# A change to a kernel

A Trainium2 kernel in raw Bass. Each change is traced through the code before it is run; then its result is given, and at the end why.

## The inputs

From the reference program:

~~~python
D_MODEL = 1024
BATCH = 1
SEQ = 512
DEPTH = 1
CONV_W = D_MODEL // 2
N_HEADS = 8
HEAD_DIM = (D_MODEL - CONV_W) // N_HEADS
ATTN_W = N_HEADS * HEAD_DIM
IN_COLS = 3 * CONV_W + 3 * ATTN_W
CONV_K = 3
D_FF = 2816
PLE_DIM = 256
DILATED_PAIRS = ((128, 1), (512, 4), (2048, 16))
BLOCK = 128
EPS = 1e-6
MIX_WIDTH = D_MODEL
A_HEADS = 4
A_DV = MIX_WIDTH // 2 // A_HEADS
A_DK = A_DV // 2
B_HEADS = 4
B_DV = MIX_WIDTH // 2 // B_HEADS
B_DK = B_DV // 2
A_QK = A_HEADS * A_DK
A_V = A_HEADS * A_DV
B_QK = B_HEADS * B_DK
B_V = B_HEADS * B_DV
GLA_RANK = 16
GLA_GATE_TEMP = 16.0
CONV_W_2 = 3
CHUNK = 64
IN_WIDTHS = (2 * A_QK, A_V, A_V, 4 * A_HEADS, B_QK, B_QK, B_V, B_V, 2 * GLA_RANK)
IN_COLS_2 = 2 * A_QK + A_V + A_V + 4 * A_HEADS + B_QK + B_QK + B_V + B_V + 2 * GLA_RANK
_drawn_inputs = setup_inputs
def setup_inputs(seed=0):
    out = dict(first_inputs(seed))
    for name, value in second_inputs(seed + 1).items():
        if name != "x":
            out[name + "_2"] = value
    return out
def setup_inputs(seed=0):
    import zlib
    import numpy as np
    out = dict(_drawn_inputs(seed))
    spreads = {}
    factors = {'conv_b': 7.12,
     'ffn_conv_b': 8.0,
     'g_ple': 6.096,
     'mlstm_conv_b_2': 4.954,
     'mlstm_norm_2': 3.201,
     'gla_b_2': 34.865,
     'ffn_conv_b_2': 6.084,
     'gla_norm_2': 5.644}
    for name, (base, spread) in spreads.items():
        noise = np.random.default_rng([zlib.crc32(name.encode()), seed]).standard_normal(out[name].shape)
        drawn = base * np.exp(spread * noise) if base else spread * noise
        out[name] = __import__('jax').numpy.asarray(drawn.astype(out[name].dtype))
    for name, factor in factors.items():
        out[name] = (out[name] * factor).astype(out[name].dtype)
    return out
~~~

## The kernel

This version passes the check below. Parts that the changes do not touch are left out, as marked.

~~~python
from contextlib import ExitStack
import concourse.bass as bass
from concourse import mybir
F32 = mybir.dt.float32
F32R = mybir.dt.float32r
ALU = mybir.AluOpType
ACT = mybir.ActivationFunctionType
P = 128
T = 512
NT = T // P
D = 1024
DK = D // P
DFF = 2816
FC = DFF // P
CW = 512
CK = CW // P
H1 = 8
HD = 64
H2 = 4
DV = 128
UW = 8 * P
NS = 6
# ... lines 23 to 37 left out
NPRM = _param_columns()
class Stage:
    def __init__(self, sem, base):
        self.sem = sem
        self.base = base
UNITS = {}
# ... lines 44 to 49 left out
        UNITS[name] = (at, n)
# ... lines 51 to 55 left out
WB = 4
def tokens(j, n=1):
    return slice(j * P, (j + n) * P)
def build(nc, dram, out):
    ctx = ExitStack()
    with ctx:
        base = [(nc.sbuf_base + 63) // 64 * 64]
        def put(name, shape, dt, at=None):
            size = 4
            for s in shape[1:]:
                size *= s
            if at is None:
                at = base[0]
                base[0] += (size + 31) // 32 * 32
            return nc.alloc_sbuf_tensor_at(name, shape, dt, offset=at)
        KB = 1024
        X = put("X", [P, DK, T], F32)
        S_at = base[0]
# ... lines 74 to 76 left out
        AH = put("AH", [P, DK, T], F32R)
        AL = put("AL", [P, DK, T], F32R)
        WL_at = base[0]
        RAW = put("RAW", [P, NS, UW], F32)
        WL = put("WL", [P, NS, UW], F32R, WL_at)
        WH = put("WH", [P, NS, UW], F32R)
        TMP_at = base[0]
        TMP = put("TMP", [P, 4, T], F32)
        PAD = put("PAD", [P, 2, T + 2], F32)
        ACC = put("ACC", [P, T], F32)
# ... lines 87 to 89 left out
        CST = put("CST", [P, 3, P], F32)
        COL = put("COL", [P, 256], F32)
        VA_at = base[0]
        VA = put("VA", [P, NT, H2, DV + 1], F32)
        STK = put("STK", [P, T], F32)
        SEL = put("SEL", [P, 8 * P], F32)
        NEG = put("NEG", [P, 2, P], F32)
        assert base[0] <= nc.sbuf_usable_end, (base[0], nc.sbuf_usable_end)
        IDENT, INVD, BONE = (CST[:, i, :] for i in range(3))
        YH = put("YH", [P, DK, T], F32R, S_at)
        YL = put("YL", [P, DK, T], F32R, S_at + 16 * KB)
        YC = put("YC", [P, CK, T], F32, S_at + 8 * KB)
        QT = put("QT", [P, CK, T], F32, S_at + 32 * KB)
        KT = put("KT", [P, CK, T], F32, S_at + 40 * KB)
# ... lines 104 to 111 stand in the diff
        PIN = put("PIN", [P, 2, T], F32, TMP_at)
        PH = put("PH", [P, 2, T], F32R, TMP_at + 4 * KB)
        PL = put("PL", [P, 2, T], F32R, TMP_at)
        SG = put("SG", [P, DK, T], F32, S_at + 32 * KB)
        PP = put("PP", [P, DK, T], F32, S_at + 48 * KB)
        GH = put("GH", [P, DK, T], F32R, S_at)
        GL = put("GL", [P, DK, T], F32R, S_at + 16 * KB)
        R = S_at + 32 * KB
        VB = put("VB", [P, NT, CW], F32, R)
        YB = put("YB", [P, H2, T], F32, R + 8 * KB)
# ... lines 122 to 138 left out
        PS = ctx.enter_context(nc.psum_tensor("PS", [P, 8, T], F32))
        CUMP = PS[:, 2:4, :]
        pb = [PS[:, i, :] for i in range(8)]
        def sem(name):
            return ctx.enter_context(nc.semaphore(name))
        def prm(name, i=0, rows=slice(0, P)):
            return PRM[rows, PCOLS[name] + i:PCOLS[name] + i + 1]
# ... lines 146 to 150 left out
        def ge(eng, s, v, more=0):
            if isinstance(s, Stage):
                s, more = s.sem, more + s.base
            eng.wait_ge(s, v + more)
# ... lines 155 to 166 left out
        EPS_C, EPS64_C, ONE_C = prm("eps", 0), prm("eps", 1), prm("eps", 2)
        s_raw = [sem(f"s_raw{i}") for i in range(NS)]
        s_hi = sem("s_hi")
        s_split = sem("s_split")
        s_used = sem("s_used")
# ... lines 172 to 174 left out
        s_bt = sem("s_bt")
# ... lines 176 to 178 left out
        s_ac = sem("s_ac")
# ... lines 180 to 184 left out
        s_x = stages("x", ("ffn", "ple", "mix2", "ffn2", "fpost"), DK)
        s_gh, s_gl = stages("gh", SPLIT, DK), stages("gl", SPLIT, DK)
        s_sq, s_acc = stages("sq", ALL, DK), stages("acc", ALL, DK)
        s_ms, s_sd, s_rs = stages("ms", ALL, 1), stages("sd", ALL, 1), stages("rs", ALL, 1)
        s_z, s_zsq, s_hms, s_hsd, s_qk = (sem(f"s_{w}") for w in ("z", "zsq", "hms", "hsd", "qk"))
        s_v, s_rc, s_rcd = sem("s_v"), sem("s_rc"), sem("s_rcd")
        s_cuf, s_cx, s_c0, s_yc, s_ycsq, s_ycacc, s_ycms, s_ycsd, s_yn, s_yl = (
            sem(f"s_{w}") for w in ("cuf", "cx", "c0", "yc", "ycsq", "ycacc", "ycms", "ycsd", "yn", "yl"))
        s_s, s_sc, s_nm, s_e, s_pt, s_ptc, s_pv, s_ya, s_yss, s_yan, s_yt, s_yh = (
            sem(f"s_{w}") for w in ("s", "sc", "nm", "e", "pt", "ptc", "pv", "ya", "yss", "yan", "yt", "yh"))
        s_ynh = sem("s_ynh")
        FS = {"ffn": {}, "ffn2": {}}
        for w in ("pad", "t1", "ta", "t3", "act", "up", "h", "sh", "sl"):
            s_chunk = sem(f"s_ffn_{w}")
            FS["ffn"][w], FS["ffn2"][w] = Stage(s_chunk, 0), Stage(s_chunk, FC)
        s_pin, s_ph, s_pl, s_pgt, s_sg, s_pm, s_ppj, s_pp = (
            sem(f"s_{w}") for w in ("pin", "ph", "pl", "pgt", "sg", "pm", "ppj", "pp"))
        s_gr = sem("s_gr")
        s_gx = sem("s_gx")
        s_gm = sem("s_gm")
        s_kqc, s_xgc = sem("s_kqc"), sem("s_xgc")
# ... lines 206 to 211 stand in the diff
        TBANK = (7, 0, 1, 7, 0, 1, 7, 4)
        s_mn = sem("s_mn")
        OWN = 3
        PBANK = (2, 3, 7, 1)
        s_mix, s_mix2, s_bcc = sem("s_mix"), sem("s_mix2"), sem("s_bcc")
# ... lines 217 to 221 left out
        s_apad, s_a1, s_a3, s_aqk, s_br, s_va, s_zero = (
            sem(f"s_{w}") for w in ("apad", "a1", "a3", "aqk", "br", "va", "zero"))
# ... lines 224 to 227 left out
        def width_of(u):
            for name in ("down", "down2"):
                first = UNITS[name][0]
# ... lines 231 to 234 left out
        def _(sp):
            def load_x(k):
                sp.dma_start(X[:, k:k + 2, :], dram["x"][:, k:k + 2, :]).then_inc(s_xin[k // 2], 16)
            load_x(0)
            sp.dma_start(PRM[:], dram["params"]).then_inc(s_prm, 16)
            for u in range(NU):
                slot, width = u % NS, width_of(u)
                if u >= NS:
                    sp.wait_ge(s_used, u - NS + 1)
# ... lines 244 to 248 left out
                if u == 3:
                    sp.dma_start(BT[:], dram["bias"]).then_inc(s_bt, 16)
            for k in range(DK):
                ge(sp, s_x["fpost"], k + 1)
                sp.dma_start(out[:, k, :], X[:, k, :]).then_inc(s_out, 16)
            sp.wait_ge(s_out, 16 * DK)
        @block.gpsimd
        def _(pool):
            def split(u):
                slot, width = u % NS, width_of(u)
                if u >= NS:
                    pool.wait_ge(s_used, u - NS + 1)
                pool.wait_ge(s_raw[slot], 16 * (u // NS + 1))
                nc.gpsimd.tensor_scalar(WH[:, slot, 0:width], RAW[:, slot, 0:width], 1.0, 1.0, ALU.mult, ALU.mult
                                        ).then_inc(s_hi, 1)
                pool.wait_ge(s_hi, u + 1)
                nc.gpsimd.tensor_tensor(WL[:, slot, 0:width], RAW[:, slot, 0:width],
                                        WH[:, slot, 0:width].bitcast(F32), ALU.subtract).then_inc(s_split, 1)
# ... lines 267 to 278 stand in the diff
                r = BSS[:, NT * h:NT * h + NT].rearrange("p (i o) -> p i o", o=1).to_broadcast([P, NT, DV])
                nc.gpsimd.tensor_tensor(y, y, r, ALU.mult).then_inc(s_ybr, 1)
            split_range(UNITS["br"][0] + 2, UNITS["wo2"][0] + NS)
            for m in range(H2):
                pool.wait_ge(s_y2h, m + 1)
                nc.gpsimd.tensor_tensor(YL[:, H2 + m, :], BR[:, m, :], YH[:, H2 + m, :].bitcast(F32),
                                        ALU.subtract).then_inc(s_y2p, 1)
            split_range(UNITS["wo2"][0] + NS, UNITS["ffn2"][0] + NS)
            def over_rms(n, mix, done, tiles):
                ge(pool, s_rs[n], 1)
# ... lines 289 to 294 left out
        def _(pe):
            def mm3(o, lh, ll, rh, rl, start, stop):
                nc.tensor.matmul(o, lh, rh, start=start, stop=False)
                nc.tensor.matmul(o, lh, rl, start=False, stop=False)
                return nc.tensor.matmul(o, ll, rh, start=False, stop=stop)
            def ready(u):
                pe.wait_ge(s_split, u + 1)
# ... lines 302 to 310 left out
            def col_unit(u, o, hi, lo, each=None):
                return col_tiles(u, range(DK), range(DK), o, hi, lo, each)
            def side_by_side(u0, banks, hi, lo, each, before):
                for n in range(len(banks)):
                    ready(u0 + n)
                for k in range(DK):
                    if k in before:
                        before[k]()
                    ge(pe, each, k + 1)
                    for n, b in enumerate(banks):
                        s = (u0 + n) % NS
                        ins = mm3(pb[b], WH[:, s, tokens(k)], WL[:, s, tokens(k)], hi[:, k, :], lo[:, k, :],
                                  k == 0, k == DK - 1)
                        if k == DK - 1:
                            ins.then_inc(s_used, 1)
# ... lines 326 to 352 left out
            for u in range(8):
                ready(u0 + u)
                if u >= 2:
                    pe.wait_ge(s_z, u - 1)
                col_unit(u0 + u, pb[u % 2], AH, AL, s_gl["mix"] if u == 0 else None).then_inc(s_used, 1)
# ... lines 358 to 361 left out
            for n in range(4):
                u = UNITS["v"][0] + n
                ready(u)
                if n == 0:
                    ge(pe, s_sd["mix"], 1)
                    pe.wait_ge(s_rcd, 1)
# ... lines 368 to 441 stand in the diff
                    for w, s in enumerate((S["pad"], S["up"])):
                        u = u0 + 2 * c + w
                        ready(u)
                        wait(pe, s, 0, 1, c - FB + 1)
                        col_unit(u, pb[2 * (c % FB) + w], AH, AL, each).then_inc(s_used, 1)
                        if each is not None and w == 0:
                            statistic(norm)
                if f == "ffn2":
                    pe.wait_ge(s_mix, DK)
                    side_by_side(u0, range(4), AH, AL, s_gl[norm], {DK - 1: lambda: statistic(norm)})
                else:
                    ge(pe, s_x["ffn"], DK - 2)
                    chunk(0, s_gl[norm])
                    chunk(1)
                for c in range(2, FC):
                    chunk(c)
                u0 = UNITS[down][0]
                def down_tile(m):
                    k0 = 0
                    wait(pe, free, 0, 1, m - 1)
                    for q, nt in enumerate(DOWN_TILES):
                        u = u0 + 4 * m + q
                        ready(u)
                        if q == 3 and m == 0:
                            ge(pe, S["sl"], FC)
# ... lines 467 to 487 left out
            for m in range(DK):
# ... lines 489 to 494 left out
                col_unit(u, pb[m % 2], AH, AL, s_gl["ple"] if m == 0 else None).then_inc(s_used, 1)
            def key_query_unit(name, n, bank):
                u = UNITS[name][0] + n
                ready(u)
                col_unit(u, pb[bank], GH, GL).then_inc(s_used, 1)
# ... lines 500 to 514 left out
            col_unit(u, pb[1], GH, GL, s_gl["mix2"]).then_inc(s_used, 1)
# ... lines 516 to 613 left out
            def lstm_scores(n):
                h, j = divmod(n, NT)
                hp, ht = (h % 2) * HD, h // 2
# ... lines 617 to 623 left out
            def lstm_mix(n):
# ... lines 625 to 629 left out
                for d in range(2):
                    pe.wait_ge(s_sw, 2 * n + d + 1)
                    tiles = range(j, NT) if d == 0 else range(0, j + 1)
                    for i in tiles:
                        m = NT * d + i
                        first = j == (0 if d == 0 else i) and m % 3 == 0
# ... lines 636 to 638 left out
            def output_gate(n):
# ... lines 640 to 647 left out
                ks = (range(0, 3), range(3, 6), range(6, 8))[third]
# ... lines 649 to 702 left out
            for m in range(WB, DK):
                ready(u0 + m)
                pe.wait_ge(s_mix, m - WB + 1)
                col_unit(u0 + m, pb[m % WB], YH, YL).then_inc(s_used, 1)
# ... lines 707 to 711 left out
        def _(act):
            n_ac = [0]
            def link(ins):
                n_ac[0] += 1
                ins.then_inc(s_ac, 1)
                act.wait_ge(s_ac, n_ac[0])
            A = nc.scalar.activation
            def norm_tile(n, gain, i, per, j, hi, x=None, split=True):
                src = at(X, i, j, per) if x is None else x
                if split:
                    wait(act, s_x[n], i, per, j + 1)
                    A(at(hi, i, j, per), src, ACT.Copy, scale=prm_at(gain, 0, i, per, j)).then_inc(s_gh[n].sem, 1)
                wait(act, s_acc[n], i, per, j - 1)
                A(SQ[:, j % 2, :], src, ACT.Square).then_inc(s_sq[n].sem, 1)
            def norm_root(n, bank=6):
                ge(act, s_ms[n], 1)
                A(RS[:], pb[bank], ACT.Sqrt, bias=EPS_C).then_inc(s_sd[n].sem, 1)
            act.wait_ge(s_prm, 16)
            for k in range(DK):
                if k % 2 == 0:
                    act.wait_ge(s_xin[k // 2], 16)
                A(AH[:, k, :], X[:, k, :], ACT.Copy, scale=prm("g_mix", k)).then_inc(s_gh["mix"].sem, 1)
                if k >= 2:
                    ge(act, s_acc["mix"], k - 1)
                A(SQ[:, k % 2, :], X[:, k, :], ACT.Square).then_inc(s_sq["mix"].sem, 1)
            norm_root("mix")
            A(RC, pb[7][:, 0:NT], ACT.Sqrt, bias=EPS_C).then_inc(s_rcd, 1)
            def head_root(u):
                act.wait_ge(s_hms, u + 1)
                q = u < CK
                A(SC[:, u % 2, :], pb[2 + u % 2], ACT.Sqrt, bias=EPS64_C if q else EPS_C,
                  scale=1.0 if q else 1.0 / HD).then_inc(s_hsd, 1)
            for u in range(8):
                act.wait_ge(s_z, u + 1)
                if u >= 2:
                    act.wait_ge(s_hms, u - 1)
                A(TMP[:, 2 + u % 2, :], TMP[:, u % 2, :], ACT.Square).then_inc(s_zsq, 1)
                if u >= 1:
                    if u >= 3:
                        act.wait_ge(s_qk, u - 2)
# ... lines 752 to 757 stand in the diff
                A(V[:, t, :], pb[4 + t], ACT.Copy, scale=RC[:, t:t + 1]).then_inc(s_v, 1)
            def conv_first(j):
                act.wait_ge(s_cx, j + 1)
                if j == 0:
                    act.wait_ge(s_qk, 8)
                    act.wait_ge(s_hms, 8)
                if j >= 1:
                    act.wait_ge(s_yc, j)
                A(TMP[:, 2, :], PAD[:, 0, 0:T], ACT.Identity, bias=prm("cb", j), scale=prm("cw", j)
                  ).then_inc(s_c0, 1)
            def conv_square(j):
                act.wait_ge(s_yc, j + 1)
                if j == 0:
                    ge(act, s_ms["mix"], 1)
                if j >= 2:
# ... lines 773 to 809 stand in the diff
                A(YH[:, CK + b, :], pb[4 + b], ACT.Copy, scale=prm("g_oa", b)).then_inc(s_yh, 1)
            def x_tiles(n, gain, hi):
                for m in range(DK):
                    norm_tile(n, gain, m // 2, 2, m % 2, hi)
            x_tiles("ffn", "g_ffn", AH)
            def ffn(f, norm, func, down):
                S = FS[f]
                norm_root(norm)
                def chunk(i, j):
                    wait(act, S["pad"], i, 2, j + 1)
                    wait(act, S["h"], i, 2, j - 1)
                    A(TMP[:, j, :], PAD[:, j, 0:T], ACT.Identity, bias=prm_at("fcb" + sfx, 0, i, 2, j),
                      scale=prm_at("fcw" + sfx, 0, i, 2, j)).then_inc(S["t1"].sem, 1)
                    wait(act, S["t3"], i, 2, j + 1)
                    A(TMP[:, j, :], TMP[:, j, :], func).then_inc(S["act"].sem, 1)
                    wait(act, S["h"], i, 2, j + 1)
                    A(at(SH, i, j, 2), TMP[:, 2 + j, :], ACT.Copy).then_inc(S["sh"].sem, 1)
# ... lines 827 to 830 left out
                if f == "ffn":
# ... lines 832 to 834 left out
                    for q in range(2):
                        A(PH[:, q, :], PIN[:, q, :], ACT.Copy).then_inc(s_ph, 1)
# ... lines 837 to 847 left out
            for m in range(DK):
# ... lines 849 to 852 left out
                A(PP[:, m, :], pb[PBANK[m % 4]], ACT.Copy).then_inc(s_pp, 1)
                if m == 3:
                    norm_root("ple")
                    act.dma_start(SEL[64:96, 0:H2 * P], dram["gla_w"]).then_inc(s_sel, 16)
            for m in range(DK + 2):
                if m < DK:
                    act.wait_ge(s_pgt, m + 1)
                    A(SG[:, m, :], TMP[:, m % 2, :], ACT.Sigmoid).then_inc(s_sg, 1)
# ... lines 861 to 863 left out
            A(RC, pb[3][:, 0:NT], ACT.Sqrt, bias=EPS_C).then_inc(s_rcd, 1)
            act.dma_start(LM[:], dram["masks"]).then_inc(s_lm, 16)
            act.dma_start(SEL[0:8, :], dram["selectors"][0:8, :]).then_inc(s_zero, 16)
            act.dma_start(NEG[:], dram["negmask"]).then_inc(s_zero, 16)
            def gate_abs(g):
                act.wait_ge(s_gm, g + 1)
                A(LOGS[g // 2][:, g % 2, :], pb[2 + g % 2], ACT.Abs, bias=prm("glab", g)).then_inc(s_gr, 1)
            def gate_exp(p):
                act.wait_ge(s_gr, 2 * (p + 1))
                A(LOGS[p], LOGS[p], ACT.Exp, scale=-1.0).then_inc(s_gx, 1)
# ... lines 874 to 955 left out
            for t in range(NT):
                A(VA[:, t, :, 0:DV], pb[4 + t].rearrange("p (h c) -> p h c", h=H2), ACT.Copy,
                  scale=RC[:, t:t + 1]).then_inc(s_va, 1)
# ... lines 959 to 988 left out
            for n in range(NT * H2 + 1):
# ... lines 990 to 1013 left out
                if n == 3 * H2 + 1:
# ... lines 1015 to 1018 left out
                    A(MSS[:, 0:3 * NT], MSS[:, 0:3 * NT], ACT.Sqrt, bias=EPS_C, scale=1.0 / DV).then_inc(s_gn, 1)
# ... lines 1020 to 1026 left out
            A(MSS[:, 3 * NT:], MSS[:, 3 * NT:], ACT.Sqrt, bias=EPS_C, scale=1.0 / DV).then_inc(s_gn, 1)
            high_turned(range(3, 4))
            for m in range(DK):
                act.wait_ge(s_used, UNITS["wo2"][0] + m + 1)
                norm_tile("post", None, m // 2, 2, m % 2, None, x=pb[m % WB], split=False)
                A(MIX[:, m, :], pb[m % WB], ACT.Copy, scale=prm("post2", m)).then_inc(s_mix, 1)
# ... lines 1033 to 1037 left out
        def _(dve):
            V_ = nc.vector
            n_vc = [0]
            def link(ins):
                n_vc[0] += 1
                ins.then_inc(s_vc, 1)
                dve.wait_ge(s_vc, n_vc[0])
# ... lines 1045 to 1049 left out
            def add_square(n, i, per, j):
                wait(dve, s_sq[n], i, per, j + 1)
                if i == 0 and j == 0:
                    V_.tensor_copy(ACC[:], SQ[:, 0, :]).then_inc(s_acc[n].sem, 1)
                else:
                    wait(dve, s_acc[n], i, per, j)
                    V_.tensor_tensor(ACC[:], ACC[:], SQ[:, j % 2, :], ALU.add).then_inc(s_acc[n].sem, 1)
            def norm_reciprocal(n, columns=0):
                ge(dve, s_sd[n], 1)
                V_.reciprocal(RS[:], RS[:]).then_inc(s_rs[n].sem, 1)
                ge(dve, s_rs[n], 1)
                if columns:
                    dve.wait_ge(s_rcd, columns)
                    V_.reciprocal(RC, RC).then_inc(s_rc, 1)
# ... lines 1064 to 1070 left out
            def normed(u):
                dve.wait_ge(s_hsd, u + 1)
                r = SC[:, u % 2, :]
                link(V_.reciprocal(r, r))
                V_.scalar_tensor_tensor((QT if u < CK else KT)[:, u % CK, :], TMP[:, u % 2, :],
                                        prm("qg" if u < CK else "kg"), r, ALU.mult, ALU.mult).then_inc(s_qk, 1)
            for u in range(8):
                dve.wait_ge(s_used, gq + u + 1)
                if u >= 2:
                    normed(u - 2)
                    dve.wait_ge(s_qk, u - 1)
                    dve.wait_ge(s_zsq, u - 1)
# ... lines 1083 to 1088 stand in the diff
                V_.tensor_tensor(TMP[:, 0, :], pb[(3 * j) % 2], RS[:], ALU.mult).then_inc(s_cuf, 1)
            def conv_x(j):
                dve.wait_ge(s_used, uc + 3 * j + 2)
                V_.tensor_tensor(TMP[:, 1, :], pb[(3 * j + 1) % 2], RS[:], ALU.mult).then_inc(s_cuf, 1)
                dve.wait_ge(s_cuf, 3 * j + 2)
                V_.tensor_tensor(PAD[:, 0, 2:T + 2], TMP[:, 0, :], TMP[:, 1, :], ALU.mult).then_inc(s_cx, 1)
            def conv_b(j):
                dve.wait_ge(s_c0, j + 1)
                t = TMP[:, 2, :]
                link(V_.scalar_tensor_tensor(t, PAD[:, 0, 1:T + 1], prm("cw", CK + j), t, ALU.mult, ALU.add))
                link(V_.scalar_tensor_tensor(t, PAD[:, 0, 2:T + 2], prm("cw", 2 * CK + j), t, ALU.mult, ALU.add))
                dve.wait_ge(s_used, uc + 3 * j + 3)
                V_.tensor_tensor(t, t, pb[(3 * j + 2) % 2], ALU.mult).then_inc(s_cuf, 1)
                dve.wait_ge(s_cuf, 3 * j + 3)
                V_.tensor_tensor(YC[:, j, :], t, RS[:], ALU.mult).then_inc(s_yc, 1)
            def conv_sum(j):
                dve.wait_ge(s_ycsq, j + 1)
                if j == 0:
                    V_.tensor_copy(ACC[:], SQ[:, 0, :]).then_inc(s_ycacc, 1)
                else:
# ... lines 1109 to 1166 stand in the diff
            add_square("ffn", 3, 2, 1)
            low("ffn", "g_ffn", 3, 2, 1, AH, AL)
            def ffn(f, norm, down):
                S, u0 = FS[f], UNITS[f][0]
                sfx, o = ("", 2) if f == "ffn" else ("2", 1)
                norm_reciprocal(norm)
                def up(i, j):
                    wait(dve, s_used, i, 4, u0 + 2 * j + 2)
                    wait(dve, S["sl"], i, 2, j - 1)
                    V_.tensor_tensor(TMP[:, 2 + j, :], pb[2 * ((2 * i + j) % FB) + 1], RS[:], ALU.mult).then_inc(S["up"].sem, 1)
                def chunk(i, j):
                    wait(dve, s_used, i, 4, u0 + 2 * j + 1)
                    wait(dve, S["t3"], i, 2, j - 1)
                    V_.tensor_tensor(PAD[:, j, o:o + T], pb[2 * ((2 * i + j) % FB)], RS[:], ALU.mult).then_inc(S["pad"].sem, 1)
# ... lines 1181 to 1185 left out
                    V_.scalar_tensor_tensor(t, PAD[:, j, 1:T + 1], prm_at("fcw" + sfx, FC, i, 2, j), t,
                                            ALU.mult, ALU.add).then_inc(S["ta"].sem, 1)
                    wait(dve, S["ta"], i, 2, j + 1)
                    V_.scalar_tensor_tensor(t, PAD[:, j, 2:T + 2], prm_at("fcw" + sfx, 2 * FC, i, 2, j), t,
                                            ALU.mult, ALU.add).then_inc(S["t3"].sem, 1)
# ... lines 1191 to 1197 left out
                    V_.tensor_tensor(at(SL, i, j, 2), TMP[:, 2 + j, :], at(SH, i, j, 2).bitcast(F32),
                                     ALU.subtract).then_inc(S["sl"].sem, 1)
# ... lines 1200 to 1207 left out
                def tile(i, j):
                    if f == "ffn":
                        wait(dve, s_used, i, 8, u0 + 4 * (j + 1))
                        V_.tensor_tensor(at(X, i, j, 2), at(X, i, j, 2), pb[4 + j], ALU.add
                                         ).then_inc(s_x["ple"].sem, 1)
# ... lines 1213 to 1472 left out
            for m in range(DK):
                dve.wait_ge(s_mix, m + 1)
                link(V_.tensor_tensor(MIX[:, m, :], MIX[:, m, :], RS[:], ALU.mult))
                V_.tensor_tensor(X[:, m, :], X[:, m, :], MIX[:, m, :], ALU.add).then_inc(s_x["ffn2"].sem, 1)
# ... lines 1477 to 1484 left out
            for m in range(DK):
# ... lines 1486 to 1489 left out
                V_.tensor_tensor(X[:, m, :], X[:, m, :], MIX2[:, m, :], ALU.add).then_inc(s_x["fpost"].sem, 1)
def _masks(np):
# ... lines 1492 to 1500 left out
    bias = (log[:, None] - slopes[None, :, None] * np.maximum(dist, 0)[:, None]).astype(np.float32)
# ... lines 1502 to 1510 left out
    neg[:, 0] = np.where(r[:, None] <= r[None], 0.0, -1e30)
    neg[:, 1] = np.where(r[:, None] >= r[None], 0.0, -1e30)
    return consts, bias, masks.reshape(P, 7 * HD), sel.reshape(P, 8 * P), neg
def _column_units(np, w):
    k, c = w.shape
# ... lines 1516 to 1521 stand in the diff
    out = np.zeros((c // P * 4, P, UW), w.dtype)
    a = 0
    for q, n in enumerate(DOWN_TILES):
        out[q::4, :, 0:n * P] = v[:, :, a:a + n].reshape(c // P, P, n * P)
        a += n
    return out
def _layout(np, a):
    g = lambda n: a[n][0]
    w_in, w2 = g("w_in"), g("w_in_2")
    cb, cc, cx, wq, wk, wv = np.split(w_in, 6, axis=1)
    conv = np.stack([_column_units(np, x) for x in (cc, cx, cb)], axis=1).reshape(12, P, UW)
    gate_up = lambda x, y: np.stack([_column_units(np, x), _column_units(np, y)], axis=1).reshape(2 * FC, P, UW)
    proj = _column_units(np, g("w_ple_proj")).reshape(2, 4, P, 2 * P).transpose(0, 2, 1, 3).reshape(2, P, UW)
    o = np.cumsum([0, 512, 512, 512, 16, 256, 256, 512, 512, 32])
    aqk, av, ao, ag, bq, bk, bv, br, blr = (w2[:, o[i]:o[i + 1]] for i in range(9))
    small = np.zeros((D, P), w2.dtype)
    small[:, 0:4], small[:, 4:8] = ag[:, 0:4], ag[:, 8:12]
    small[:, 32:36], small[:, 36:40] = ag[:, 4:8], ag[:, 12:16]
# ... lines 1540 to 1546 stand in the diff
        _column_units(np, aqk), _row_units(np, av), _column_units(np, br), _column_units(np, g("w_out_2")),
        gate_up(g("ffn_w_gate_2"), g("ffn_w_up_2")), _down_units(np, g("ffn_w_down_2"))], axis=0)
    gw = np.zeros((32, 2, 2, P), w2.dtype)
    for d in range(2):
        gw[16 * d:16 * d + 16, :, d] = g("gla_w2_2")[d].reshape(16, 2, P)
    prm = np.zeros((P, NPRM), np.float32)
    def put(name, v, rows=slice(0, P)):
        prm[rows, PCOLS[name]:PCOLS[name] + v.shape[1]] = v
    cols = lambda v: v.reshape(-1, P).T
# ... lines 1556 to 1572 left out
def kernel(**inputs):
# ... lines 1574 to 1577 left out
    w, gw, prm = _layout(np, a)
    consts, bias, masks, sel, neg = _masks(np)
# ... lines 1580 to 1590 left out
~~~

## The check

Each version is built for the chip and then run in the instruction-level simulator with its race detector on. The run must end, and the outputs must be finite and agree with the reference within bounds. A version can fail by a data race, a semaphore race, a deadlock, NaN or inf, wrong values, a read of memory that it has not written, or a refusal by the build. The simulator fills memory that was never written with NaN and refuses most reads of bytes that still belong to an earlier tile. The race detector takes semaphore waits and drains, with what follows from them, as order. Queue order serves between TensorE's matmuls and transposes, except in the row-tile case below; on another engine it does not order a compute instruction's write after an earlier compute instruction's read, whatever the distance. It also counts as data races, when nothing orders them, two engines on one PSUM bank and 32-partition quadrant, reads included; two matmuls from different row tiles of one tiling mode into one bank and quadrant; and two Pool instructions in which different Q7 cores both read or both write the same 16 partitions, the cores being counted from each operand's start partition. A wait on an engine's compute instruction covers its earlier compute instructions. Most reads of SBUF or PSUM bytes last written under another tensor's name are refused, padding included.

## Change 1, to the kernel above

~~~diff
--- before.py
+++ after.py
@@ -104,8 +104,18 @@
         V = put("V", [P, NT, CW], F32, S_at + 48 * KB)
         BT = put("BT", [P, H1, T], F32, S_at + 56 * KB)
         YA = put("YA", [P, NT, CW], F32, S_at + 72 * KB)
+        QH = put("QH", [P, CK, T], F32R, S_at + 24 * KB)
+        QL = put("QL", [P, CK, T], F32R, S_at + 32 * KB)
+        KH = put("KH", [P, CK, T], F32R, VA_at)
+        KL = put("KL", [P, CK, T], F32R, S_at + 40 * KB)
         SC = put("SC", [P, 2, T], F32, S_at + 80 * KB)
         PT = put("PT", [P, 2, T], F32, S_at + 84 * KB)
+        SCORES = (SC[:, 0, :], SC[:, 1, :], SEL[:, 0:T], SEL[:, T:2 * T])
+        TURNED = (PT[:, 0, :], PT[:, 1, :], STK[:], PAD[:, 1, 1:T + 1])
+        CN = TMP[:, 0:2, :]
+        WOB = (2, 3, 0, 1)
+        PAIRS = NT * H1 // 2
+        EARLY = 4
         RC = COL[:, 252:256]
         MX, NM, DEN, RD = (COL[:, 32 * i:32 * i + 32] for i in range(1, 5))
         YS = COL[:, 160:164]
@@ -206,6 +216,7 @@
         s_brr, s_bsr, s_ym, s_yg = sem("s_brr"), sem("s_bsr"), sem("s_ym"), sem("s_yg")
         s_ysr = sem("s_ysr")
         s_num = sem("s_num")
+        s_qh, s_ql, s_wod, s_woc, s_xw = sem("s_qh"), sem("s_ql"), sem("s_wod"), sem("s_woc"), sem("s_xw")
         s_ybr = sem("s_ybr")
         s_y2p = sem("s_y2p")
         STAB = (TMP[:, 2:4, :], STB)
@@ -267,12 +278,7 @@
             def split_range(first, end):
                 for u in range(first, end):
                     split(u)
-            split_range(0, UNITS["wo"][0] + NS)
-            pool.wait_ge(s_ysr, 1)
-            for i in range(NT):
-                nc.gpsimd.tensor_tensor(YA[:, i, :], YA[:, i, :], YS[:, i:i + 1].to_broadcast([P, CW]), ALU.mult
-                                        ).then_inc(s_yan, 1)
-            split_range(UNITS["wo"][0] + NS, UNITS["br"][0] + 2)
+            split_range(0, UNITS["br"][0] + 2)
             pool.wait_ge(s_bsr, 1)
             for h in range(H2):
                 y = YB[:, h, :].rearrange("p (i c) -> p i c", i=NT)
@@ -368,74 +374,125 @@
                 row_unit(u, n, AH, AL).then_inc(s_used, 1)
                 if n == 0:
                     head_sums(7)
-            steps = NT * H1
+            def conv_unit(cu):
+                u = UNITS["conv"][0] + cu
+                ready(u)
+                if cu == 0:
+                    pe.wait_ge(s_z, 8)
+                if cu >= 2:
+                    pe.wait_ge(s_cuf, cu - 1)
+                col_unit(u, pb[cu % 2], AH, AL).then_inc(s_used, 1)
             def score_step(n):
-                i, h = NT - 1 - n // H1, n % H1
-                w, hp, ht = (i + 1) * P, (h % 2) * HD, h // 2
+                i, ht = NT - 1 - n // CK, n % CK
+                w = (i + 1) * P
                 if n == 0:
-                    pe.wait_ge(s_qk, 8)
+                    pe.wait_ge(s_ql, 8)
                     pe.wait_ge(s_hsd, 8)
-                if n >= 2:
-                    pe.wait_ge(s_sc, n - 1)
-                nc.tensor.matmul(pb[2 + n % 2][:, 0:w], QT[hp:hp + HD, ht, tokens(i)], KT[hp:hp + HD, ht, 0:w],
-                                 start=True, stop=True).then_inc(s_s, 1)
+                else:
+                    pe.wait_ge(s_sc, 2 * n)
+                for q, k, part in ((QH, KH, 0), (QH, KL, 1), (QL, KH, 2)):
+                    for hh in range(2):
+                        r = slice(hh * HD, (hh + 1) * HD)
+                        ins = nc.tensor.matmul(pb[2 + hh][:, 0:w], q[r, ht, tokens(i)], k[r, ht, 0:w],
+                                               start=(part == 0), stop=(part == 2))
+                ins.then_inc(s_s, 1)
             def turn_step(n):
-                i = NT - 1 - n // H1
-                pe.wait_ge(s_e, n + 1)
+                i = NT - 1 - n // CK
                 if n == 0:
                     pe.wait_ge(s_v, NT)
-                if n >= 2:
-                    pe.wait_ge(s_ptc, n - 1)
-                for j in range(i + 1):
-                    ins = nc.tensor.transpose(pb[4 + n % 2][:, tokens(j)], SC[:, n % 2, tokens(j)], IDENT)
-                ins.then_inc(s_pt, 1)
+                for hh in range(2):
+                    pe.wait_ge(s_e, 2 * n + hh + 1)
+                    if n:
+                        pe.wait_ge(s_ptc, 2 * n + hh - 1)
+                    for j in range(i + 1):
+                        ins = nc.tensor.transpose(pb[4 + hh][:, tokens(j)], SCORES[2 * (n % 2) + hh][:, tokens(j)],
+                                                  IDENT)
+                    ins.then_inc(s_pt, 1)
             def value_step(n):
-                i, h = NT - 1 - n // H1, n % H1
-                pe.wait_ge(s_ptc, n + 1)
+                i, ht = NT - 1 - n // CK, n % CK
                 if n >= 2:
                     pe.wait_ge(s_ya, n - 1)
-                for j in range(i + 1):
-                    ins = nc.tensor.matmul(pb[6 + n % 2][:, 0:HD], PT[:, n % 2, tokens(j)],
-                                           V[:, j, h * HD:(h + 1) * HD], start=(j == 0), stop=(j == i))
+                for hh in range(2):
+                    pe.wait_ge(s_ptc, 2 * n + hh + 1)
+                    h = 2 * ht + hh
+                    for j in range(i + 1):
+                        ins = nc.tensor.matmul(pb[6 + n % 2][:, hh * HD:(hh + 1) * HD],
+                                               TURNED[2 * (n % 2) + hh][:, tokens(j)],
+                                               V[:, j, h * HD:(h + 1) * HD], start=(j == 0), stop=(j == i))
                 ins.then_inc(s_pv, 1)
-            for n in range(steps + 2):
-                if n < steps:
+            uo = UNITS["wo"][0]
+            def out_tiles(u, place, ks, first, o, start, stop):
+                s = u % NS
+                for k in ks:
+                    c = tokens(CK * place + k - first)
+                    ins = mm3(o, WH[:, s, c], WL[:, s, c], YH[:, k, :], YL[:, k, :],
+                              start and k == first, stop and k == first + CK - 1)
+                return ins
+            def out_early(n):
+                m, half = divmod(n, 2)
+                u = uo + m // 2
+                if half == 0 and m % 2 == 0:
+                    ready(u)
+                if half == 0:
+                    if m == 0:
+                        pe.wait_ge(s_yl, CK)
+                        pe.wait_ge(s_ycsd, 1)
+                    if m >= 2:
+                        pe.wait_ge(s_xw, m - 1)
+                ins = out_tiles(u, m % 2, range(2 * half, 2 * half + 2), 0, pb[m % 2], True, True)
+                if half:
+                    ins.then_inc(s_used if m % 2 else s_woc, 1)
+            for cu in range(8):
+                conv_unit(cu)
+            for n in range(PAIRS + 2):
+                if n < PAIRS:
                     score_step(n)
-                    for t in range(3 * n, 3 * n + 3):
-                        cu, k = divmod(t, DK)
-                        u = UNITS["conv"][0] + cu
-                        if k == 0:
-                            ready(u)
-                            if cu == 0:
-                                pe.wait_ge(s_z, 8)
-                            if cu >= 2:
-                                pe.wait_ge(s_cuf, cu - 1)
-                        ins = mm3(pb[cu % 2], WH[:, u % NS, tokens(k)], WL[:, u % NS, tokens(k)],
-                                  AH[:, k, :], AL[:, k, :], k == 0, k == DK - 1)
-                        if k == DK - 1:
-                            ins.then_inc(s_used, 1)
-                if 1 <= n <= steps:
+                if n < 4:
+                    conv_unit(8 + n)
+                if n == 6:
+                    pe.wait_ge(s_ycacc, CK)
+                    pe.wait_ge(s_cuf, 12)
+                    nc.tensor.matmul(pb[0], INVD, ACC[:], start=True, stop=True).then_inc(s_ycms, 1)
+                if 9 <= n <= 16:
+                    out_early(n - 9)
+                if 1 <= n <= PAIRS:
                     turn_step(n - 1)
                 if n >= 2:
                     value_step(n - 2)
-            pe.wait_ge(s_ycacc, CK)
-            pe.wait_ge(s_cuf, 12)
-            nc.tensor.matmul(pb[0], INVD, ACC[:], start=True, stop=True).then_inc(s_ycms, 1)
             def turn_attention():
-                pe.wait_ge(s_ptc, steps)
-                pe.wait_ge(s_ya, steps)
+                pe.wait_ge(s_ptc, 2 * PAIRS)
+                pe.wait_ge(s_ya, PAIRS)
                 for i in range(NT):
                     pe.wait_ge(s_yan, i + 1)
                     for b in range(CK):
                         ins = nc.tensor.transpose(pb[4 + b][:, tokens(i)], YA[:, i, tokens(b)], IDENT)
                 ins.then_inc(s_yt, 1)
-            pe.wait_ge(s_ycsd, 1)
-            pe.wait_ge(s_sc, steps)
-            side_by_side(UNITS["wo"][0], range(WB), YH, YL, s_yl, {CK: turn_attention})
-            for m in range(WB, DK):
-                ready(UNITS["wo"][0] + m)
-                ge(pe, s_x["ffn"], m - WB + 1)
-                col_unit(UNITS["wo"][0] + m, pb[m % WB], YH, YL).then_inc(s_used, 1)
+            pe.wait_ge(s_sc, 2 * PAIRS)
+            for m in range(4):
+                u = uo + 2 + m // 2
+                if m % 2 == 0:
+                    ready(u)
+                if m >= 2:
+                    pe.wait_ge(s_xw, m + 1)
+                ins = out_tiles(u, m % 2, range(CK), 0, pb[WOB[m]], True, False)
+                if m % 2:
+                    ins.then_inc(s_used, 1)
+            turn_attention()
+            ready(uo + 4)
+            ready(uo + 5)
+            for k in range(CK, DK):
+                pe.wait_ge(s_yl, k + 1)
+                for m in range(4):
+                    ins = out_tiles(uo + 4 + m // 2, m % 2, (k,), CK, pb[WOB[m]], False, True)
+                    if m % 2 and k == DK - 1:
+                        ins.then_inc(s_used, 1)
+            for m in range(4, DK):
+                u = uo + 4 + m // 2
+                if m % 2 == 0:
+                    ready(u)
+                ge(pe, s_x["ffn"], m - 3)
+                out_tiles(u, m % 2, range(CK, DK), CK, pb[WOB[m % 4]], True, True).then_inc(
+                    s_used if m % 2 else s_wod, 1)
             def ffn(f, norm, down, free):
                 S, u0 = FS[f], UNITS[f][0]
                 def chunk(c, each=None):
@@ -752,6 +809,10 @@
                     head_root(u - 1)
             act.wait_ge(s_qk, 6)
             head_root(7)
+            for u in range(8):
+                act.wait_ge(s_qk, u + 1)
+                A((QH if u < CK else KH)[:, u % CK, :], (QT if u < CK else KT)[:, u % CK, :], ACT.Copy
+                  ).then_inc(s_qh, 1)
             act.wait_ge(s_rc, 1)
             act.wait_ge(s_used, UNITS["v"][0] + 4)
             for t in range(NT):
@@ -773,37 +834,52 @@
                     act.wait_ge(s_ycacc, j - 1)
                 A(SQ[:, j % 2, :], YC[:, j, :], ACT.Square).then_inc(s_ycsq, 1)
             def attention_square(i):
-                act.wait_ge(s_ya, H1 * (NT - i))
+                act.wait_ge(s_ya, CK * (NT - i))
                 A(TMP[:, 3, :], YA[:, i, :], ACT.Square, accum_out=YS[:, i:i + 1]).then_inc(s_yss, 1)
                 act.wait_ge(s_yss, NT - i)
-            steps = NT * H1
-            for n in range(steps + 1):
-                if n < steps:
-                    w = (NT - n // H1) * P
-                    act.wait_ge(s_nm, n + 1)
-                    A(SC[:, n % 2, 0:w], SC[:, n % 2, 0:w], ACT.Exp, bias=NM[:, n:n + 1],
-                      accum_out=DEN[:, n:n + 1]).then_inc(s_e, 1)
+            def conv_high(j):
+                act.wait_ge(s_yn, j + 1)
+                A(YH[:, j, :], CN[:, j % 2, :], ACT.Copy).then_inc(s_ynh, 1)
+            conv_first(0)
+            conv_square(0)
+            conv_first(1)
+            conv_square(1)
+            conv_first(2)
+            for n in range(PAIRS + 1):
+                if n < PAIRS:
+                    w = (NT - n // CK) * P
+                    for hh in range(2):
+                        e, sc = 2 * n + hh, SCORES[2 * (n % 2) + hh][:, 0:w]
+                        act.wait_ge(s_nm, e + 1)
+                        A(sc, sc, ACT.Exp, bias=NM[:, e:e + 1], accum_out=DEN[:, e:e + 1]).then_inc(s_e, 1)
                 if n >= 1:
                     m = n - 1
-                    w = (NT - m // H1) * P
-                    act.wait_ge(s_pt, m + 1)
-                    if m >= 2:
-                        act.wait_ge(s_pv, m - 1)
-                    A(PT[:, m % 2, 0:w], pb[4 + m % 2][:, 0:w], ACT.Copy).then_inc(s_ptc, 1)
-                if n % H1 == 4 and n > H1:
-                    attention_square(NT - n // H1)
-                if n % 8 == 6:
-                    conv_first(n // 8)
-                if n % 8 == 1 and n > 8:
-                    conv_square(n // 8 - 1)
-            conv_square(3)
+                    w = (NT - m // CK) * P
+                    for hh in range(2):
+                        act.wait_ge(s_pt, 2 * m + hh + 1)
+                        if m >= 2:
+                            act.wait_ge(s_pv, m - 1)
+                        A(TURNED[2 * (m % 2) + hh][:, 0:w], pb[4 + hh][:, 0:w], ACT.Copy).then_inc(s_ptc, 1)
+                if n == 2:
+                    conv_square(2)
+                if n == 3:
+                    conv_first(3)
+                if n == 5:
+                    conv_square(3)
+                if n == 6:
+                    attention_square(3)
+                    act.wait_ge(s_ycms, 1)
+                    A(TMP[:, 3, :], pb[0], ACT.Sqrt, bias=EPS_C, scale=float(D) / CW).then_inc(s_ycsd, 1)
+                if n in (7, 8):
+                    conv_high(2 * (n - 7))
+                    conv_high(2 * (n - 7) + 1)
+                if n == 10:
+                    act.wait_ge(s_yl, CK)
+                    attention_square(2)
+                if n == 14:
+                    attention_square(1)
             attention_square(0)
             link(A(YS, YS, ACT.Sqrt, bias=EPS_C, scale=1.0 / CW))
-            act.wait_ge(s_ycms, 1)
-            A(TMP[:, 3, :], pb[0], ACT.Sqrt, bias=EPS_C, scale=float(D) / CW).then_inc(s_ycsd, 1)
-            for j in range(CK):
-                act.wait_ge(s_yn, j + 1)
-                A(YH[:, j, :], SC[:, j % 2, :], ACT.Copy).then_inc(s_ynh, 1)
             act.wait_ge(s_yt, 1)
             act.wait_ge(s_yl, CK)
             for b in range(CK):
@@ -1083,6 +1159,11 @@
                 V_.tensor_tensor(TMP[:, u % 2, :], pb[u % 2], RS[:], ALU.mult).then_inc(s_z, 1)
             for u in (6, 7):
                 normed(u)
+            for u in range(8):
+                dve.wait_ge(s_qh, u + 1)
+                q = u < CK
+                V_.tensor_tensor((QL if q else KL)[:, u % CK, :], (QT if q else KT)[:, u % CK, :],
+                                 (QH if q else KH)[:, u % CK, :].bitcast(F32), ALU.subtract).then_inc(s_ql, 1)
             uc = UNITS["conv"][0]
             def conv_c(j):
                 dve.wait_ge(s_used, uc + 3 * j + 1)
@@ -1109,58 +1190,91 @@
                     dve.wait_ge(s_ycacc, j)
                     V_.tensor_tensor(ACC[:], ACC[:], SQ[:, j % 2, :], ALU.add).then_inc(s_ycacc, 1)
             def attention_out(n):
-                i, h = NT - 1 - n // H1, n % H1
-                dve.wait_ge(s_e, n + 1)
-                link(V_.reciprocal(RD[:, n:n + 1], DEN[:, n:n + 1]))
+                i, ht = NT - 1 - n // CK, n % CK
+                rd = RD[:, 2 * n:2 * n + 2]
+                dve.wait_ge(s_e, 2 * n + 2)
+                link(V_.reciprocal(rd, DEN[:, 2 * n:2 * n + 2]))
                 dve.wait_ge(s_pv, n + 1)
-                V_.tensor_scalar(YA[:, i, h * HD:(h + 1) * HD], pb[6 + n % 2][:, 0:HD], RD[:, n:n + 1], None,
-                                 ALU.mult).then_inc(s_ya, 1)
-            dve.wait_ge(s_bt, 16)
-            steps = NT * H1
-            for n in range(steps + 3):
-                if n < steps:
-                    i, h = NT - 1 - n // H1, n % H1
-                    w = (i + 1) * P
-                    dve.wait_ge(s_s, n + 1)
-                    if n >= 2:
-                        dve.wait_ge(s_pt, n - 1)
-                    V_.tensor_tensor_reduce(SC[:, n % 2, 0:w], pb[2 + n % 2][:, 0:w], BT[:, h, T - w:T], 1.0, -3e38,
-                                            ALU.add, ALU.max, MX[:, n:n + 1]).then_inc(s_sc, 1)
-                    dve.wait_ge(s_sc, n + 1)
-                    V_.tensor_scalar(NM[:, n:n + 1], MX[:, n:n + 1], -1.0, None, ALU.mult).then_inc(s_nm, 1)
-                if n >= 3:
-                    attention_out(n - 3)
-                j, r = divmod(n, 8)
-                if r == 3 and j < CK:
-                    if j:
-                        dve.wait_ge(s_yc, j)
-                    conv_c(j)
-                if r == 5 and j < CK:
-                    conv_x(j)
-                if r == 0 and 1 <= j:
-                    conv_b(j - 1)
-                if r == 2 and 1 <= j:
-                    conv_sum(j - 1)
-            dve.wait_ge(s_ac, 1)
-            V_.reciprocal(YS, YS).then_inc(s_ysr, 1)
-            dve.wait_ge(s_ycsd, 1)
-            link(V_.reciprocal(TMP[:, 3, :], TMP[:, 3, :]))
-            for j in range(CK):
+                V_.tensor_tensor(YA[:, i, tokens(ht)].rearrange("p (h c) -> p h c", h=2),
+                                 pb[6 + n % 2][:, 0:P].rearrange("p (h c) -> p h c", h=2),
+                                 rd.rearrange("p (h o) -> p h o", o=1).to_broadcast([P, 2, HD]), ALU.mult
+                                 ).then_inc(s_ya, 1)
+            def conv_normed(j):
                 if j >= 2:
                     dve.wait_ge(s_yl, j - 1)
-                V_.scalar_tensor_tensor(SC[:, j % 2, :], YC[:, j, :], prm("g_oc", j), TMP[:, 3, :],
+                V_.scalar_tensor_tensor(CN[:, j % 2, :], YC[:, j, :], prm("g_oc", j), TMP[:, 3, :],
                                         ALU.mult, ALU.mult).then_inc(s_yn, 1)
                 dve.wait_ge(s_ynh, j + 1)
                 dve.wait_ge(s_yn, j + 1)
-                V_.tensor_tensor(YL[:, j, :], SC[:, j % 2, :], YH[:, j, :].bitcast(F32), ALU.subtract
+                V_.tensor_tensor(YL[:, j, :], CN[:, j % 2, :], YH[:, j, :].bitcast(F32), ALU.subtract
                                  ).then_inc(s_yl, 1)
+            conv_c(0)
+            conv_x(0)
+            conv_b(0)
+            conv_c(1)
+            conv_sum(0)
+            conv_x(1)
+            conv_b(1)
+            conv_c(2)
+            conv_sum(1)
+            conv_x(2)
+            dve.wait_ge(s_bt, 16)
+            for n in range(PAIRS + 2):
+                if n < PAIRS:
+                    i, ht = NT - 1 - n // CK, n % CK
+                    w = (i + 1) * P
+                    dve.wait_ge(s_s, n + 1)
+                    for hh in range(2):
+                        e = 2 * n + hh
+                        if n >= 2:
+                            dve.wait_ge(s_pt, e - 3)
+                        V_.tensor_tensor_reduce(SCORES[2 * (n % 2) + hh][:, 0:w], pb[2 + hh][:, 0:w],
+                                                BT[:, 2 * ht + hh, T - w:T], 1.0, -3e38, ALU.add, ALU.max,
+                                                MX[:, e:e + 1]).then_inc(s_sc, 1)
+                        dve.wait_ge(s_sc, e + 1)
+                        V_.tensor_scalar(NM[:, e:e + 1], MX[:, e:e + 1], -1.0, None, ALU.mult).then_inc(s_nm, 1)
+                if n >= 2:
+                    attention_out(n - 2)
+                if n == 1:
+                    conv_b(2)
+                if n == 2:
+                    conv_c(3)
+                    conv_sum(2)
+                if n == 3:
+                    conv_x(3)
+                if n == 4:
+                    conv_b(3)
+                if n == 5:
+                    conv_sum(3)
+                if n == 7:
+                    dve.wait_ge(s_ycsd, 1)
+                    link(V_.reciprocal(TMP[:, 3, :], TMP[:, 3, :]))
+                if n in (7, 8):
+                    conv_normed(2 * (n - 7))
+                    conv_normed(2 * (n - 7) + 1)
+                if n in (11, 13, 15, 17):
+                    m = (n - 11) // 2
+                    if m % 2:
+                        dve.wait_ge(s_used, UNITS["wo"][0] + m // 2 + 1)
+                    else:
+                        dve.wait_ge(s_woc, m // 2 + 1)
+                    V_.tensor_tensor(X[:, EARLY + m, :], X[:, EARLY + m, :], pb[m % 2], ALU.add).then_inc(s_xw, 1)
+            dve.wait_ge(s_ac, 1)
+            link(V_.reciprocal(YS, YS))
+            for i in range(NT):
+                V_.tensor_scalar(YA[:, i, :], YA[:, i, :], YS[:, i:i + 1], None, ALU.mult).then_inc(s_yan, 1)
             for b in range(CK):
                 dve.wait_ge(s_yh, b + 1)
                 V_.scalar_tensor_tensor(YL[:, CK + b, :], pb[4 + b], prm("g_oa", b),
                                         YH[:, CK + b, :].bitcast(F32), ALU.mult, ALU.subtract).then_inc(s_yl, 1)
             for m in range(DK):
-                dve.wait_ge(s_used, UNITS["wo"][0] + m + 1)
-                V_.tensor_tensor(X[:, m, :], X[:, m, :], pb[m % WB], ALU.add).then_inc(s_x["ffn"].sem, 1)
+                if m >= EARLY and m % 2 == 0:
+                    dve.wait_ge(s_wod, (m - EARLY) // 2 + 1)
+                else:
+                    dve.wait_ge(s_used, UNITS["wo"][0] + 5 + m // 2)
+                if m >= EARLY:
+                    dve.wait_ge(s_xw, m - EARLY + 1)
+                V_.tensor_tensor(X[:, m, :], X[:, m, :], pb[WOB[m % 4]], ALU.add).then_inc(s_x["ffn"].sem, 1)
                 if m:
                     low("ffn", "g_ffn", (m - 1) // 2, 2, (m - 1) % 2, AH, AL)
                     add_square("ffn", (m - 1) // 2, 2, (m - 1) % 2)
@@ -1516,6 +1630,9 @@
     return w.reshape(k // P, P, c // P, P).transpose(2, 1, 0, 3).reshape(c // P, P, k)
 def _row_units(np, w):
     return w.reshape(4, 2, P, T).transpose(0, 2, 1, 3).reshape(4, P, 2 * T)
+def _half_units(np, w):
+    v = _column_units(np, w).reshape(4, 2, P, 2, T).transpose(3, 0, 2, 1, 4).reshape(2, 4, P, UW)
+    return np.concatenate([v[0, 2:4], v[0, 0:2], v[1]], axis=0)
 def _down_units(np, w):
     k, c = w.shape
     v = w.reshape(k // P, P, c // P, P).transpose(2, 1, 0, 3)
@@ -1540,7 +1657,7 @@
     small[:, 64:96] = blr
     ubk, ubq, ubv = _column_units(np, bk), _column_units(np, bq), _row_units(np, bv)
     w = np.concatenate([
-        _column_units(np, wq), _column_units(np, wk), _row_units(np, wv), conv, _column_units(np, g("w_out")),
+        _column_units(np, wq), _column_units(np, wk), _row_units(np, wv), conv, _half_units(np, g("w_out")),
         gate_up(g("w_gate"), g("w_up")), _down_units(np, g("w_down")), proj, _column_units(np, g("w_ple_gate")),
         ubv[0:2], _column_units(np, small), ubk[0:1], ubv[2:3], ubq[0:1], ubv[3:4], _row_units(np, ao), ubk[1:2],
         ubq[1:2],
~~~

### Trace

1. Hunks in order.
- Buffers: QH at S_at+24K, QL over QT, KH at VA_at, KL over KT. SCORES takes SC and both halves of SEL. TURNED takes PT, STK and `PAD[:, 1, 1:T + 1]`. CN is TMP 0:2.
- Semaphores s_qh, s_ql, s_wod, s_woc and s_xw are added.
- Pool: the YA scaling is removed and its splits become one range.
- PE: scores in pairs with three f32r products, banks 2/3. Turns use banks 4/5, values 6/7, early w_out banks 0/1, late w_out WOB = (2,3,0,1).
- ACT: Q/K high copies, convolution work moved, two exps and two copies per pair.
- DVE: Q/K lows, paired reductions, early X adds, YA scaling.
- Host: `_half_units` for w_out.

2. Sizes. QH is 4·512·4 = 8192 bytes and covers S_at+24K to 32K. That is YL tiles 4..7, written only after s_yh, when scores are over. KH is 8192 bytes; VA is 4·4·129·4 = 8256, so KH stays inside it. QL is written by DVE from QT after `dve.wait_ge(s_qh, u + 1)`, so ACT's read of QT is finished. PE waits `s_ql, 8`. Both matmul operands are F32R.

3. Are the score matmuls a row-tile conflict? Rows 0:64 always write bank 2 and rows 64:128 always write bank 3, so the tiles never share a bank. Earlier users of 2/3 were the head sums, read before s_hsd 8. Trip n waits `s_sc, 2 * n`, both reductions of pair n-1. DVE waits on the last matmul, which covers the earlier ones. This holds.

4. Score slots. Pair n uses SCORES[2(n%2)+hh]. DVE waits `s_pt, e - 3`: for n=2, hh=0, e=4 it is s_pt 1, pair 0's first turn. For n=15, hh=1 it is 28, pair 13's second turn. PE reuses bank 4+hh after s_ptc 2n+hh-1, exactly pair n-1's copy. ACT reuses TURNED after s_pv m-1, pair m-2. Value bank 6+n%2 waits s_ya n-1. The two value groups share a bank in separate columns, but the first is complete before the second starts. V's reads of 4..7 are covered by s_v NT.

5. Convolution chain, for deadlock. PE runs units 0..7 first; unit 7 needs s_cuf 6, from conv_b(1), which needs unit 5 and ACT's conv_first(1). All precede the loops. At n=0 PE does unit 8; DVE n=1 conv_b(2) uses it. Unit 10 at PE n=2 needs cuf 9, from DVE n=1. Unit 11 at n=3 needs cuf 10, from DVE n=2. Then conv_x(3) at 3, conv_first(3) at ACT 3, conv_b(3) at DVE 4, square at ACT 5, sum at DVE 5, ms matmul at PE 6, sqrt at ACT 6, reciprocal at DVE 7. No cycle. At ACT 6 `s_ya` 4 comes from DVE 5, which needs value_step(3) at PE 5.

6. CN and TMP 3. CN replaces TMP 0/1, last read by conv_x(3), which s_cx and s_c0 cover. conv_normed(j) waits s_yl j-1 for slot reuse. TMP 3 is overwritten by attention_square(2) only after `act.wait_ge(s_yl, CK)`.

7. Early output tiles. `_half_units` gives half 0 of tiles 4..7, half 0 of tiles 0..3, then half 1 of 0..7. PE uses uo+0,1 early, uo+2,3 for m 0..3, and uo+4..7 for the second halves: matching. Column CK*place+k-first also matches. Step 1 of m=0 ends at PE n=10, DVE adds at 11; m=2 at PE 13 waits s_xw 1 from DVE 11; m=3 ends at PE 16, DVE adds at 17, the last trip of 18. Later m=2,3 use banks 0/1 after s_xw 3 and 4. Final waits: m=0,1 need unit uo+4 done, base+5; m=7 needs base+8; m=4,6 use s_wod 1,2. Right.

8. YA scaling. DVE waits s_ac 1 from ACT's linked sqrt, links its reciprocal, then increments s_yan four times; PE waits i+1. The removed Pool work takes its s_ysr wait with it, so no orphan wait appears. The new attention_out has one PSUM input, which is legal.

9. SEL, STK and VA. The printed SEL loads (rows 64:96 and 0:8) come after attention. VA's ones column and STK's initialisation are in omitted lines, so nothing is concluded there.

10. PAD as TURNED[3]. Who relies on the edge columns? The first ffn has `sfx, o = ("", 2)` and writes `PAD[:, j, o:o + T]`, columns 2..513. ACT then reads `PAD[:, j, 0:T]` and DVE reads `PAD[:, j, 1:T + 1]`. For j=1 columns 0 and 1 must still be zero. TURNED[3] is columns 1..512, so every odd pair's second head writes column 1. The last is n=15, i=0, w=128: column 1 receives the transposed exp row of query 0. With causal bias, key 0 gives exp(0)=1 on partition 0 and other keys give about 0.

11. Is column 1 cleared again before the ffn? The printed attention tail, `low`, `norm_reciprocal(norm)`, `up` and the opening of `chunk` hold no memset of PAD. conv_x/conv_first need zeros in PAD 0's edge before attention, so clearing occurs in the omitted DVE opening. Whether omitted ffn lines clear again is not printed. A slice 2:T+2 would have kept the pair; this one does not. No wait is missing: the stale value is written memory under the same name, hence no refusal and no race.

12. Effect. In every odd chunk (11 of 22), partition 0 gets about 1·tap added at token 0 (middle tap) and token 1 (first tap). The activation times up carries it through w_down into all outputs of tokens 0 and 1, and the second mixer spreads it. It is finite and far above three-product f32r error, though few channels carry it.

13. Weighing. Slot counts, banks and ordering close; the one place that fails on printed lines is `PAD[:, 1, 1:T + 1]` over the ffn's zero column 1. The run should end with finite outputs that differ at the first tokens. The remaining doubt is an unseen re-clear or a loose bound.

Verdict before the run: it gives wrong values (chance of passing: 33 in 100).

### Result

The version failed with a data race.

~~~text
PsumBankConflict: PSUM bank conflict (core 0): DVE READ(PS) and the earlier PE WRITE(PS) both use PSUM bank 0, partitions 0-31, and nothing orders them: the earlier instruction is PE instruction #1061 and engine DVE is only synchronized with PE instructions through #1042.
Prior Instruction I-3026 :  PE Matmult wait:S[s_gl]>=11 out=[dt.float32@PS_set:[[4096, 128], [1, 512]]] in=[dt.float32r@AH_52_set+1024:[[4096, 128], [1, 512]], dt.float32r@WH_56_set+2304:[[6144, 128], [1, 128]]] start_tensor_calc=False stop_tensor_calc=False tile_size=(128, 128) tile_position=(0, 0) 
Current Instruction I-9883 : DVE TensorTensor wait:S[s_xw]>=3 out=[dt.float32@X_49_set+3072:[[4096, 128], [1, 512]]] in=[dt.float32@X_49_set+3072:[[4096, 128], [1, 512]], dt.float32@PS_set:[[4096, 128], [1, 512]]] op=AluOpType.add  update:S[s_x]++1
~~~

## Trying a fix

DVE's line waits `s_xw` for 3 and reads X at 3072 = 6·512: the final add of m=6, whose bank is `WOB[2]` = 0. PE's line reads AH after `s_gl` reaches 11, likely base 8 plus 3: ffn chunk 0, k=2, into `pb[0]`. PE enters that chunk after `ge(pe, s_x["ffn"], DK - 2)`, six adds. Six freed banks 0 and 1 under `m % WB`; the changed WOB puts m=6 and m=7 there, so eight are needed. Waiting for DK on PE supplies both reads and keeps WOB, which the early tiles in banks 0/1 impose. Separately, step 10's slice overwrites column 1 of `PAD[:, 1]`, which ffn likely needs zero; starting at column 2 keeps it.

~~~diff
--- before.py
+++ after.py
@@ -112,5 +112,5 @@
         PT = put("PT", [P, 2, T], F32, S_at + 84 * KB)
         SCORES = (SC[:, 0, :], SC[:, 1, :], SEL[:, 0:T], SEL[:, T:2 * T])
-        TURNED = (PT[:, 0, :], PT[:, 1, :], STK[:], PAD[:, 1, 1:T + 1])
+        TURNED = (PT[:, 0, :], PT[:, 1, :], STK[:], PAD[:, 1, 2:T + 2])
         CN = TMP[:, 0:2, :]
         WOB = (2, 3, 0, 1)
@@ -508,5 +508,5 @@
                     side_by_side(u0, range(4), AH, AL, s_gl[norm], {DK - 1: lambda: statistic(norm)})
                 else:
-                    ge(pe, s_x["ffn"], DK - 2)
+                    ge(pe, s_x["ffn"], DK)
                     chunk(0, s_gl[norm])
                     chunk(1)
~~~

After eight adds, every read of banks 0 to 3 precedes chunk 0. Those adds wait on output tiles that PE issues earlier, and on ACT and DVE work, so no cycle appears. The moved slice ends at column 513, which ffn's own `o = 2` write replaces in each chunk before its taps read it. The remaining risk is hidden initialisation of VA, STK or SEL, overwritten by attention, and anything later that the race masked. Chance of passing: 77 in 100.

The patched version passed the check.

The run confirms the PE wait, though the patched version was not run on a chip. "so eight are needed" goes too far: seven cover bank 0, and bank 1's unit follows the first unit's likely k = 7 wait, whose code is left out. The eighth count likely orders more than the race needs. Early tiles do not "impose" the late tiles' WOB banks. The PAD hunk rests on left-out lines and, untested alone, is unproven.

## Why change 1 failed

The check counts two engines on one PSUM bank and quadrant with no order between them as a data race. The Trainium skill's PSUM page calls TensorE writing while VectorE reads one bank and quadrant a hardware error. Before the change, tiles 6 and 7 used banks 2 and 3 through `pb[m % WB]`, clear of the first chunk. On a chip (not run) the chunk may also overwrite tile 6 before it is added.

The trace in hindsight. Step 7 followed the output tiles to their additions and stopped: "m=2,3 use banks 0/1 after s_xw 3 and 4". It checked entry into banks 0 and 1, but not who takes them after m=6 and 7. No step visited `ge(pe, s_x["ffn"], DK - 2)`, an unchanged line printed just below the changed loop. Step 13's "banks and ordering close" is therefore false, and so is its claim that the `PAD` slice is the one place that fails on printed lines.

Steps 10 to 13 forecast wrong values from `PAD[:, 1, 1:T + 1]`. The race ended the first run before any values were compared, and the patched version moves that slice, so neither run decides the suspicion. Step 11 itself saw that the re-clear was not printed, yet step 13 ranked the suspicion as the finding. The slot arithmetic of steps 4 and 5 recounts correctly.

To carry over. When a change permutes which PSUM bank each output tile uses, recheck the unchanged waits of the next phase: a threshold such as `DK - 2` frees particular banks only under the old tile-to-bank order.
